# A change to a kernel

A Trainium2 kernel in raw Bass. Each change is traced through the code before it is run; then its result is given, and at the end why.

## The inputs

From the reference program:

~~~python
D_MODEL = 1024
BATCH = 1
SEQ = 256
DEPTH = 2
HEAD_DIM = 64
A_HEADS = 8
B_HEADS = 8
M_HEADS = 4
M_HEAD_DIM = 128
BRANCH_WIDTH = 512
N_BRANCH = 3
MOBA_BLOCK = 256
MOBA_TOPK = 3
IDX_HEADS = 8
IDX_DIM = 64
IDX_TOPK_MAX = 256
N_MEM = 256
ROPE_THETA = 500000.0
ROT_FRACTION = 4
Q_BLOCK = 128
RMS_EPS = 1e-6
IN_WIDTHS = (
    BRANCH_WIDTH, BRANCH_WIDTH, BRANCH_WIDTH, BRANCH_WIDTH,
    BRANCH_WIDTH, BRANCH_WIDTH, BRANCH_WIDTH, BRANCH_WIDTH,
    IDX_HEADS * IDX_DIM, IDX_DIM, IDX_HEADS,
    BRANCH_WIDTH, BRANCH_WIDTH,
    N_BRANCH * D_MODEL,
)
IN_COLS = sum(IN_WIDTHS)
GLA_HEADS = 4
GLA_WIDTH = GLA_HEADS * HEAD_DIM
GLA_GATE_RANK = 16
GLA_TAU = 16.0
GLA_CHUNK = 64
RWKV_HEADS = 4
RWKV_WIDTH = RWKV_HEADS * HEAD_DIM
RWKV_DECAY_RANK = 64
RWKV_ICLR_RANK = 64
RWKV_VRES_RANK = 32
RWKV_GATE_RANK = 160
RWKV_GN_EPS = 64e-5
NSA_HEADS = 8
NSA_KV_HEADS = 2
NSA_WIDTH = NSA_HEADS * HEAD_DIM
NSA_KV_WIDTH = NSA_KV_HEADS * HEAD_DIM
NSA_CMP_BLOCK = 32
def setup_inputs(seed=0):
    out = dict(first_inputs(seed))
    for name, value in second_inputs(seed + 1).items():
        if name != "x":
            out[name + "_2"] = value
    return out
def setup_inputs(seed=0):
    import zlib
    import numpy as np
    out = dict(_drawn_inputs(seed))
    spreads = {}
    factors = {'norm_g': 3.803,
     'mem_norm_g': 8.0,
     'final_g': 2.699,
     'gla_w_a2_2': 3.524,
     'gla_b_a_2': 8.0,
     'gla_ln_w_2': 7.358,
     'gla_ln_b_2': 8.0,
     'rwkv_mu_vres_2': 3.957,
     'rwkv_w2_2': 8.0,
     'rwkv_a0_2': 8.0,
     'rwkv_v0_2': 8.0,
     'rwkv_k_k_2': 40.163,
     'rwkv_k_a_2': 6.683,
     'rwkv_ln_w_2': 8.0,
     'rwkv_ln_b_2': 33.752,
     'nsa_pos_k_2': 64.0,
     'nsa_pos_v_2': 47.053}
    for name, (base, spread) in spreads.items():
        noise = np.random.default_rng([zlib.crc32(name.encode()), seed]).standard_normal(out[name].shape)
        drawn = base * np.exp(spread * noise) if base else spread * noise
        out[name] = jnp.asarray(drawn.astype(out[name].dtype))
    for name, factor in factors.items():
        out[name] = (out[name] * factor).astype(out[name].dtype)
    return out
~~~

## The kernel

This version passes the check below. Parts that the changes do not touch are left out, as marked.

~~~python
from contextlib import ExitStack
import numpy as np
import concourse.bass as bass
from concourse import mybir
P = 128
F32 = mybir.dt.float32
F32R = mybir.dt.float32r
ALU = mybir.AluOpType
ACT = mybir.ActivationFunctionType
AX_X = mybir.AxisListType.X
D = 1024
S = 256
# ... lines 13 to 15 left out
HALF = 512
BR = 512
HD = 64
# ... lines 19 to 22 left out
AQ, AK, AV, AG, BQ, BK, BV, BG, IQ = [BR * i for i in range(9)]
# ... lines 24 to 55 left out
    def done(self, ins, signal=None):
# ... lines 57 to 64 left out
class Weights:
# ... lines 66 to 72 left out
        self.to = {}
# ... lines 74 to 117 left out
    def high(self, act, upto):
        while self.to_split < len(self.items) and self.to_split <= upto:
# ... lines 120 to 127 left out
            self.nc.scalar.copy(self.part(i, 0)[:, 0:nk, 0:w], self.raw(i)[:, 0:nk, 0:w]).then_inc(self.hi_ready.sem, 1)
# ... lines 129 to 194 left out
    def read(self, eng, use, layer=None):
# ... lines 196 to 204 left out
    def empty(self, lane, ins, use, layer=None):
        i, n = self.at(use, layer), len(self.aps)
        c = self.emptied[i % n]
        c.n = i // n
        lane.done(ins, c)
# ... lines 210 to 222 left out
class Places:
    def __init__(self, ctx, nc):
        self.ctx, self.nc, self.offset = ctx, nc, {}
    def __call__(self, name, shape):
        self.offset[name] = -(-self.nc.sbuf_base // 32) * 32
        return self.ctx.enter_context(self.nc.sbuf_tensor(name, shape, F32))
    def over(self, name, place, shape, skip=0):
        return self.nc.alloc_sbuf_tensor_at(name, shape, F32R, offset=self.offset[place] + 4 * skip)
class Chip:
    def __init__(self, ctx, nc):
        def sb(name, shape, dtype=F32):
            return ctx.enter_context(nc.sbuf_tensor(name, shape, dtype))
# ... lines 235 to 291 left out
def first_layers(ctx, nc, chip, A, W, PJ, TP, layers=DEPTH):
    with ExitStack() as place:
        sb = Places(place, nc)
        H = sb("H", [P, NT, IN1])
# ... lines 296 to 355 left out
        for l in range(layers):
# ... lines 357 to 360 left out
            if True:
# ... lines 362 to 386 left out
                def _(pe):
# ... lines 388 to 392 left out
                    def hi_of(T):
                        return lambda k, t: T[:, k, t * P:(t + 1) * P]
# ... lines 395 to 527 left out
                def _(act):
                    lane = act_lane
                    if l == 0:
                        for i in range(4):
                            b = TP.read(act, ("mem", i))
                            lane.done(nc.scalar.copy(chip.memT[:, 2 * i:2 * i + 2, :], turned(b)), mem_cp)
# ... lines 534 to 581 left out
                    for k in range(max(len(LATE_PARTS), len(GROUPS1) + 2)):
# ... lines 583 to 592 left out
                        if k == len(LATE_PARTS) - 1:
                            for i in range(6):
                                b = TP.read(act, ("y", i))
                                lane.done(nc.scalar.copy(ysT[:, 2 * i:2 * i + 2, :], turned(b)), y_hi)
# ... lines 597 to 599 left out
                        if 0 <= a - 1 < len(ATT):
# ... lines 601 to 605 left out
                            lane.done(nc.scalar.copy(PT[:, (a - 1) % 2, 0:nk].rearrange("p k j s -> p (k j s)"),
# ... lines 607 to 620 left out
                    def m_high(h):
                        for i in (2 * h, 2 * h + 1):
                            b = TP.read(act, ("m", i))
                            lane.done(nc.scalar.copy(hT[:, 2 * i:2 * i + 2, :], turned(b)), m_hi)
# ... lines 625 to 641 left out
                def _(dve):
# ... lines 643 to 648 left out
                    def memory_first():
                        for i in range(4):
# ... lines 651 to 653 left out
                            lane.done(v.tensor_tensor(mn_hi[:, two, :], turned(b),
                                                      gv[:, 0, KC + 2 * i:KC + 2 * i + 2].unsqueeze(2).to_broadcast([P, 2, S]), ALU.mult))
# ... lines 656 to 676 left out
                    for i in range(4):
                        b = TP.read(dve, ("h", i))
                        lane.done(v.tensor_tensor(hT[:, 2 * i:2 * i + 2, :], turned(b),
                                                  gv[:, l, 2 * i:2 * i + 2].unsqueeze(2).to_broadcast([P, 2, S]), ALU.mult))
# ... lines 681 to 687 left out
                    def rope(c0, nh):
                        X = H[:, :, c0:c0 + nh * HD].rearrange("p t (h d) -> p t h d", d=HD)
# ... lines 690 to 694 left out
                        lane.done(v.tensor_tensor(a_, X[:, :, :, 0:16], C.unsqueeze(2).to_broadcast([P, NT, nh, 16]), ALU.mult))
                        lane.done(v.tensor_tensor(b_[:, :, :, 0:8], X[:, :, :, 8:16],
                                                  Sn[:, :, 0:8].unsqueeze(2).to_broadcast([P, NT, nh, 8]), ALU.mult))
                        lane.done(v.tensor_tensor(b_[:, :, :, 8:16], X[:, :, :, 0:8],
                                                  Sn[:, :, 8:16].unsqueeze(2).to_broadcast([P, NT, nh, 8]), ALU.mult))
                        lane.settle()
                        lane.done(v.tensor_tensor(X[:, :, :, 0:16], a_, b_, ALU.add), roped)
# ... lines 702 to 738 left out
                    def output(a):
# ... lines 740 to 746 left out
                        TP.empty(lane, v.tensor_tensor(H[:, t, c0:c0 + 4 * dv].rearrange("p (a b d) -> p b a d", a=2, b=2),
                                                       b[:, 0:4 * dv].rearrange("p (b a d) -> p b a d", a=2, b=2),
                                                       rden[:, a, :].rearrange("p (b a) -> p b a", a=2).unsqueeze(3)
                                                       .to_broadcast([P, 2, 2, dv]), ALU.mult), ("o", a))
                    for k in range(len(GROUPS1) + 2):
# ... lines 752 to 764 left out
                        elif a < len(ATT):
# ... lines 766 to 773 left out
                            else:
                                bias = (chip.cbias if kind == "a" else bbias)[:, t, 0:nk].unsqueeze(1).to_broadcast([P, 4, nk])
# ... lines 776 to 830 left out
                    for h in range(2):
                        half = slice(h * HALF, (h + 1) * HALF)
                        for t in range(NT):
                            b = PJ.read(dve, (("out", h), t))
                            xs = x[:, t, half]
                            PJ.empty(lane, v.tensor_tensor(xs, b[:, :], xs, ALU.add), (("out", h), t))
                            if last_layer:
                                lane.settle()
                                lane.done(v.tensor_tensor(xg[:, t, half], xs, fg[:, half], ALU.mult), xg_ok)
# ... lines 840 to 855 left out
CH = 64
# ... lines 857 to 899 left out
def second_layers(ctx, nc, chip, A, out, W, PJ, TP, NB_, CB, units_banks, ST, OB, layers=DEPTH):
    with ExitStack() as place:
        sb = Places(place, nc)
        x, xT, masks = chip.x, chip.xT, chip.masks
        H = sb("H2", [P, NT, IN2])
# ... lines 905 to 931 left out
        NS = H[:, :, HALF:2 * HALF]
        DD = [H[:, :, HALF + kv * S:HALF + (kv + 1) * S] for kv in range(2)]
        KPt = H[:, :, NQ:NQ + HALF]
        VT = H[:, :, NKC:NKC + S]
        Us = H[:, :, GG:GG + S]
        Y = H[:, :, GQ:GQ + HALF]
        PTf = LD[:, 0:2, :]
        Wb, Qb = (EE[:, n:n + 2, :].rearrange("p c (u d) -> p (c u) d", d=CH) for n in (0, 2))
        SP = [sb("SP", [P, 4, P]), LD[:, 2:4, :].rearrange("p a (b n) -> p (a b) n", b=2)]
        gate = sb("gate", [P, NT, 24])
        fst = sb("fst", [P, 3, NT])
        junk = EP.rearrange("p a s -> p (a s)")
        st = sb("st2", [P, 4, 16])
        nmx = sb("nmx2", [P, len(SUMS2), 4])
        den = sb("den2", [P, len(SUMS2), 4])
        fac = sb("fac2", [P, len(SUMS2), 4])
        nmc, dnc, fcc = (sb(n, [P, NT, 8]) for n in ("nmxc", "denc", "facc"))
        bn = sb("bn", [P, NT, 2, 6])
        mv = sb("mv", [P, NT, 2])
        top_of = {}
        def carve(part, shape):
            n = int(np.prod(shape))
            o = top_of.get(part, 0)
            top_of[part] = o + n
            assert o + n <= 10240, part
            names = "abcd"[:len(shape)]
            return arena[:, o:o + n].rearrange(f"p ({' '.join(names)}) -> p {' '.join(names)}", **dict(zip(names, shape)))
        SC = carve("rec", [8, P])
        PN = carve("rec", [2, 2, S])
        RB, RK = carve("rec", [8, P]), carve("rec", [8, P])
        qT = carve("rec", [4, S])
        KT = carve("rec", [2, S])
        TT, T_, LA, AK = (carve("rec", [8, P]) for _ in range(4))
        ra, rb = (u.rearrange("p (t w) n -> p t (w n)", t=NT) for u in (T_, LA))
        x_lo = sb.over("x_low", "arena", [P, KC, S])
        x1_lo = sb.over("x1_low", "FT", [P, KC, S])
        carve("ffn", [FC, S])
        aT = sb.over("aT", "arena", [P, FC, S])
        ln = carve("ffn", [4, D])
        sg = EE.rearrange("p (t c) s -> p t (c s)", t=2)
        scb, ptb, ob = chip.bank(4), chip.bank(5), chip.bank(0)
        ev, before = {}, {}
        def E(name):
            if name not in ev:
                ev[name] = Count(ctx, nc, "e_" + name)
            return ev[name]
        act_lane = Lane(ctx, nc, nc.scalar, "act2")
        dve_lane = Lane(ctx, nc, nc.vector, "dve2")
        HEADS = [(par, c, t) for par in range(2) for c in range(2) for t in range(NT)]
        def turned(b, n=2):
            return b[:, 0:n * S].rearrange("p (c t) -> p c t", c=n)
        def both(b):
            return b[:, :].rearrange("p (c t) -> p c t", c=2)
        def heads(a):
            _, t, _, q = GROUPS2[a]
            return (range(4) if t == 0 else range(2 * q, 2 * q + 2)), P * (t + 1)
        def last_of(s):
# ... lines 989 to 994 stand in the diff
          XB, GB = units_banks[l]
          for u in (PJ, TP, NB_, CB, XB, GB, ST, OB, W):
              u.layer = L
          def ring_of(n):
              return XB if n < 3 else GB
          spare = [nc.alloc_sbuf_tensor_at(f"spare{l}_{n}", [P, 4 * HALF], F32,
                                           offset=chip.parts_at + 4 * 4 * HALF * ((W.kth[W.begin(("out_nsa", 0))] + n) % SPLIT))
                   for n in range(SPLIT)]
          VV = spare[1][:, 0:1024].rearrange("p (u n) -> p u n", u=8)
          gl = [spare[1][0:2 * NC, 1024 + 512 * n:1536 + 512 * n] for n in range(2)]
          pc = spare[2][:, 0:256].rearrange("p (t h n) -> p t h n", t=NT, h=8)
          pcf = spare[2][:, 0:256].rearrange("p (t m) -> p t m", t=NT)
          PTc = spare[2][:, 256:512].rearrange("p (t m) -> p t m", t=NT)
          vblk = spare[2][:, 512:1024].rearrange("p (h d) -> p h d", h=8)
          tmp = spare[2][:, 1024:1536]
          kblk = spare[2][:, 1536:1568]
          HIDk = spare[2][:, 1568:1632].rearrange("p (f m) -> p f m", f=2)
          HIDv = spare[2][:, 1632:1888].rearrange("p (f b m) -> p f b m", f=2, b=4)
          sm = spare[3][:, 0:1024].rearrange("p (a n) -> p a n", a=2)
          PT = spare[3][:, 1024:2048].rearrange("p (a n) -> p a n", a=2)
          def head_cols(g, n):
              return slice(64 * g, 64 * g + 64), n
          if True:
            block = Engines(nc)
            @block.sync
            def _(sp):
                def small(m):
                    for dst, src in ((vec[:], A["vec2"][m]), (sw[:], A["smallw"][m]), (posT[:], A["pos"][m]),
                                     (w2k[:, :, 0:HD], A["nsa_wk2_2"][m].rearrange("(c p) d -> p c d", p=P)),
                                     (w2k[:, :, HD:P], A["nsa_wk2_2"][m].rearrange("(c p) d -> p c d", p=P)),
                                     (w2v[:], A["nsa_wv2_2"][m].rearrange("(c p) d -> p c d", p=P))):
                        sp.dma_start(dst, src).then_inc(E("small_in").sem, 16)
                if l == 0:
                    W.load(sp, W.begin(("in", 1)))
                    small(0)
                W.load(sp, W.begin(("gt", 3)))
                if l < layers - 1:
                    sp.wait_ge(*E("x1").at(NT))
                    small(l + 1)
                W.load(sp, W.end(("dn", 1)) + 1)
                if l == layers - 1:
                    rows = out.rearrange("(t p) d -> p t d", p=P)
                    for t in range(NT):
                        sp.wait_ge(E("x2").sem, NT * l + t + 1)
                        sp.dma_start(rows[:, t, :], x[:, t, :]).then_inc(E("out_written").sem, 16)
                    sp.wait_ge(E("out_written").sem, 16 * NT)
            @block.tensor
            def _(pe):
                def turn(use, srcs):
                    b = TP.fill(pe, use)
                    for k, src in enumerate(srcs):
                        ins = pe.transpose(b[:, k * P:(k + 1) * P], src, chip.ident[:])
                    TP.full(ins)
                def product(s, hi, lo, apart=0, parts_in=lambda n: None, first=lambda n: None):
                    n_items = W.end(s) - W.begin(s) + 1
                    for n in range(n_items - apart):
                        first(n)
# ... lines 1052 to 1055 left out
                def by_feature(T):
                    return lambda k, t: T[:, k, t * P:(t + 1) * P]
# ... lines 1058 to 1081 left out
                def units(use, par, X, R, ring=XB):
                    b = ring.fill(pe, (use, par))
                    r = slice(64 * par, 64 * par + 64)
                    for n in range(4):
                        c, t = n // 2, n % 2
                        ins = pe.matmul(b[:, n, :], X[r, c, t * P:(t + 1) * P], R[r, c, t * P:(t + 1) * P], start=True, stop=True)
# ... lines 1088 to 1253 left out
                def four(use, par, X, R):
                    b = XB.fill(pe, (use, par))
                    for u in range(4):
                        ins = pe.matmul(b[:, u, :], X[:, 4 * par + u, :], R[:, 4 * par + u, :], start=True, stop=True)
                    XB.full(ins)
                def turn_four(use, par, X):
                    b = XB.fill(pe, (use, par))
                    for u in range(4):
                        ins = pe.transpose(b[:, u, :], X[:, 4 * par + u, :], chip.ident[:])
                    XB.full(ins)
                def turn_back(n):
                    for par in range(2):
                        XB.taken(pe, (("X", n - 1), par))
                        turn_four(("T", n), par, TT)
                def across(n):
                    for par in range(2):
                        four(("V", n), par, LA, TT)
                def inverse(n):
                    for par in range(2):
                        XB.taken(pe, (("V", n), par))
                        XB.taken(pe, (("T", n), par))
                        four(("X", n), par, T_, VV)
# ... lines 1276 to 1282 left out
                def first_guess():
                    b = TP.fill(pe, ("W",))
                    TP.taken(pe, ("vt",))
                    XB.taken(pe, ("AK", 1))
                    for u, (par, c, t) in enumerate(HEADS):
                        ins = pe.matmul(b[:, u * CH:(u + 1) * CH], AK[:, u, :], VT[:, t, (2 * c + par) * HD:(2 * c + par + 1) * HD],
# ... lines 1289 to 1293 left out
                def outputs(t):
                    b = ST.fill(pe, ("Y", t))
                    TP.taken(pe, ("U", 2 * t + 1))
                    for c in range(2):
                        for par in range(2):
                            u, h = 4 * par + 2 * c + t, 2 * c + par
                            pe.matmul(b[:, h * HD:(h + 1) * HD], SC[:, u, :], H[:, t, GV + h * HD:GV + (h + 1) * HD],
# ... lines 1301 to 1353 left out
                for par in range(2):
                    XB.taken(pe, ("BA", par))
                    turn_four(("X", 0), par, LA)
# ... lines 1357 to 1399 left out
                for par in range(2):
                    XB.taken(pe, (("X", LEVELS - 1), par))
                b = TP.fill(pe, ("Q",))
                TP.drained(pe, ("W",))
                for u in range(8):
                    ins = pe.matmul(b[:, u * CH:(u + 1) * CH], TT[:, u, :], Wb[:, u, :], start=True, stop=True)
                TP.full(ins)
                for par in range(2):
                    b = XB.fill(pe, ("P", par))
                    for n in range(4):
                        c, t = n // 2, n % 2
                        ins = pe.matmul(b[:, n, :], BAt[:, t, 256 + c * P:256 + (c + 1) * P], TT[:, 4 * par + n, :],
                                        start=True, stop=True)
                    XB.full(ins)
                XB.drained(pe, ("P", 1))
# ... lines 1415 to 1484 left out
            def _(act):
                lane = act_lane
                sc = nc.scalar
                def x_high(t):
                    for i in range(2):
                        b = TP.read(act, ("x", t, i))
                        lane.done(sc.copy(xT[:, 4 * i:4 * i + 4, t * P:(t + 1) * P], b.rearrange("p (c n) -> p c n", c=4)), E("x_high"))
# ... lines 1492 to 1517 left out
                def taken_in(out, b, t):
                    if l == 0:
                        return sc.activation(out, b, ACT.Copy, scale=fst[:, 0, t:t + 1])
                    return sc.copy(out, b)
                def take_in(j):
                    c0, w = COLS2[j]
                    for t in range(NT):
                        b = PJ.read(act, (("in", j), t))
                        if j == 6:
                            lane.done(taken_in(DD[1][:, t].rearrange("p (g a d) -> p g a d", g=2, a=2),
                                               b[:, 0:P].rearrange("p (g d) -> p g d", g=2).unsqueeze(2).to_broadcast([P, 2, 2, HD]), t))
# ... lines 1529 to 1587 left out
                act.wait_ge(*E("cum_r").at(1))
                lane.done(sc.activation(EP[:, 2:4, :], CUM[:, 2:4, :], ACT.Exp, scale=-E_HALF), E("exps"))
                lane.done(sc.activation(EN[:, :, :], CUM[:, 2:4, :], ACT.Exp, scale=E_HALF), E("exps"))
                lane.done(sc.activation(EE[:, 2:4, :], EE[:, 2:4, :], ACT.Exp, scale=-E_HALF), E("exps"))
                if l:
                    sigmoid_of("mv", BON, V_V0)
                b = TP.read(act, ("mg",))
                TP.empty(lane, sc.copy(GT[:, :, :], both(b)), ("mg",))
                casts(("in", 4), 3)
                for t in range(NT):
                    b = NB_.read(act, (("in", 4), t))
                    lane.done(taken_in(H[:, t, 2048:NKC], b[:, 0:K_AT], t), E("gg_in"))
                casts(("in", 5), 0)
                act.wait_ge(*E("az").at(1))
                lane.done(sc.activation(GQt[:, :, :], GQt[:, :, :], ACT.Exp))
                lane.settle()
                lane.done(sc.activation(GQt[:, :, :], GQt[:, :, :], ACT.Ln, bias=1.0), E("lnz"))
                casts(("in", 5), 1)
                features(8)
                casts(("in", 5), 2)
                act.wait_ge(*E("cum_g").at(1))
                lane.done(sc.activation(EP[:, 0:2, :], CUM[:, 0:2, :], ACT.Exp, scale=1.0 / 16), E("exps"))
                lane.done(sc.activation(EE[:, 0:2, :], EE[:, 0:2, :], ACT.Exp, scale=1.0 / 16), E("exps"))
                casts(("in", 5), 3)
                casts(("in", 6), 0)
                b = TP.read(act, ("kt",))
                TP.empty(lane, sc.copy(KT[:, :, :], both(b)), ("kt",))
                lane.done(sc.copy(TT[:, :, :], chip.ident[:].unsqueeze(1).to_broadcast([P, 8, P])), E("eye"))
                for i in range(2):
                    b = TP.read(act, ("q", i))
                    TP.empty(lane, sc.copy(qT[:, 2 * i:2 * i + 2, :], turned(b)), ("q", i))
                act.wait_ge(*E("kkn").at(1))
                lane.done(sc.activation(TM, FT[:, F_GG:F_GG + 2, :], ACT.Sigmoid), E("gg_sig"))
                take_in(6)
                lane.settle()
                lane.done(sc.activation(gate[:, :, :], H[:, :, NGT:NGT + 24], ACT.Sigmoid), E("gate"))
                def exps(a):
                    hs, nk = heads(a)
                    s = SUMS2.index(GROUPS2[a][:3])
                    act.wait_ge(*E("mx").at(a + 1))
                    for n, h in enumerate(hs):
                        p = sm[:, a % 2, n * nk:(n + 1) * nk]
                        lane.done(sc.activation(p, p, ACT.Exp, bias=nmx[:, s, h:h + 1], accum_out=den[:, s, h:h + 1]),
                                  E("p") if h == hs[-1] else None)
                def turned_p(a):
                    act.wait_ge(*E("pt_full").at(a + 1))
                    if a >= 2:
                        act.wait_ge(*E("o_full").at(a - 1))
                    lane.done(sc.copy(PT[:, a % 2, :], ptb[:, :]), E("pt"))
                def nsa(a):
                    if 0 <= a - 1 < G2:
                        turned_p(a - 1)
                    if a < G2:
                        exps(a)
                def decayed(n):
                    act.wait_ge(*E("pd").at(n + 1))
                    lane.done(sc.activation(PN[:, n % 2], PN[:, n % 2], ACT.Exp, scale=1.0 / 16), E("pe"))
# ... lines 1645 to 1655 stand in the diff
                exps(0)
                decayed(0)
                turned_back(1)
                across(1)
                turned_back(2)
                across(2)
                act.wait_ge(*E("ge_in").at(1))
                lane.done(sc.activation(gl[0], gl[0], ACT.Sigmoid, scale=2.0 * 0.7978845608028654), E("ge_sig"))
                decayed(1)
                turned_p(0)
                turned_back(3)
                across(3)
                exps(1)
                kept(("kp", 0), KPt[:, 0])
                kept(("kp", 1), KPt[:, 1])
                decayed(2)
                turned_p(1)
                turned_back(4)
                across(4)
                exps(2)
                kept(("ba", 0), BAt[:, 0])
                kept(("ba", 1), BAt[:, 1])
                b = TP.read(act, ("vt",))
                TP.empty(lane, sc.copy(VT, both(b)), ("vt",))
                turned_p(2)
                turned_back(5)
                across(5)
                exps(3)
                kept(("W",), Wb.rearrange("p u d -> p (u d)"))
                decayed(3)
                turned_p(3)
                kept(("Q",), Qb.rearrange("p u d -> p (u d)"))
                for par in range(2):
                    r = slice(64 * par, 64 * par + 64)
                    b = XB.read(act, ("P", par))
                    XB.empty(lane, sc.copy(PTf[r, :, :].rearrange("p c s -> p (c s)"), b[r, :, :].rearrange("p u n -> p (u n)")), ("P", par))
                exps(4)
                for k, n in enumerate(("ln1_w_2", "ln1_b_2", "ln2_w_2", "ln2_b_2")):
                    act.dma_start(ln[:, k, :], A[n][l].partition_broadcast(P)).then_inc(E("ln_in").sem, 16)
                nsa(5)
                def state_decay(i):
                    ST.taken(act, ("D", i - 1))
                    for c in (2, 3, 0, 1):
                        lane.done(sc.activation(SP[(i + 1) % 2][:, c, :], SP[i % 2][:, c, :], ACT.Copy,
                                                scale=EP[:, c, i * CH + CH - 1:i * CH + CH]), E("decayed") if c == 1 else None)
                def between(i):
                    r = slice(64 * (i % 2), 64 * (i % 2) + 64)
                    b = TP.read(act, ("I", i))
                    TP.empty(lane, sc.copy(Y[r, i // 2, :], b[r, :]), ("I", i))
                state_decay(1)
                decayed(4)
                between(1)
                state_decay(2)
                nsa(6)
                between(2)
                decayed(5)
                between(3)
# ... lines 1713 to 1717 left out
                lane.done(sc.copy(spare[2][:, 256:512], ptb[:, 0:S]), E("pt"))
# ... lines 1719 to 1724 left out
                for i in range(2):
                    b = TP.read(act, ("n", i))
                    lane.done(sc.copy(OT[:, 4 + 2 * i:6 + 2 * i, :], turned(b)), E("n_high"))
# ... lines 1728 to 1735 left out
                for k in range(2):
# ... lines 1737 to 1740 left out
                    def x1_high(t):
                        for i in range(2):
                            b = TP.read(act, ("x1", t, i))
                            lane.done(sc.copy(xT[:, 4 * i:4 * i + 4, t * P:(t + 1) * P], b.rearrange("p (c n) -> p c n", c=4)),
# ... lines 1745 to 1755 left out
                    if k == 0:
                        x1_high(1)
                        def turned_acts(j):
                            c0, w = FCOLS[j]
                            for i in range(c0 // 256, (c0 + w) // 256):
                                b = TP.read(act, ("a", i))
                                lane.done(sc.copy(aT[:, 2 * i:2 * i + 2, :], turned(b)), E("a_high"))
# ... lines 1763 to 1780 left out
            def _(dve):
# ... lines 1782 to 1815 left out
                def roped(j, t, c0, n, col, e):
# ... lines 1817 to 1822 left out
                    X, a_, b_ = by_head(b[:, c0:c0 + n]), by_head(ra[:, t, 0:n]), by_head(rb[:, t, 0:n])
                    cos, sin = (chip.rope2[:, t, k, :].unsqueeze(1) for k in range(2))
                    lane.settle()
                    for out, u, w, d in ((a_, X, cos, slice(0, HD)), (b_[:, :, 0:32], X[:, :, 32:64], sin, slice(0, 32)),
                                         (b_[:, :, 32:64], X[:, :, 0:32], sin, slice(32, 64))):
                        w = w[:, :, d].to_broadcast([P, nh, d.stop - d.start])
# ... lines 1829 to 1833 left out
                    if j == 4:
                        a4, b4 = (u[:, 0:2].unsqueeze(2).to_broadcast([P, 2, 2, HD]) for u in (a_, b_))
# ... lines 1836 to 1847 left out
                def chunked(u):
                    return u.rearrange("p c (k t) -> p c k t", t=CH)
                def summed(c0):
# ... lines 1851 to 1854 left out
                    tt(chunked(EE[:, c0:c0 + 2, :]), cv[:, :, :, CH - 1:CH].to_broadcast([P, 2, 4, CH]), cv, ALU.subtract,
# ... lines 1856 to 1860 left out
                ts(omm[:, :], vec[:, V_MU:V_MU + 10], -1.0, 1.0, ALU.mult, ALU.add, E("omm"))
                shift(0)
                shift(1)
                lane.settle()
                for c in range(2):
                    ts(KK[:, c, :], FT[:, F_K + c, :], vec[:, V_KK + c:V_KK + c + 1], None, ALU.mult, settle=False, e=E("kk") if c else None)
                shift(2)
                shift(3)
                shift(4)
                TP.taken(dve, ("mw",))
                summed(2)
                TP.taken(dve, ("ma",))
                for c in range(2):
                    ts(BB[:, c, :], IC[:, c, :], 1.0, vec[:, V_KA + c:V_KA + c + 1], ALU.subtract, ALU.mult, settle=False)
                stt(Kn, BB[:, :, :], 1.0, Kn, ALU.add, ALU.mult)
                TP.taken(dve, ("kn",))
                ts(TM, TM, 1e-12, None, ALU.max)
                lane.settle()
                lane.done(v.reciprocal(TM, TM))
                tt(KK[:, :, :], KK[:, :, :], TM, ALU.mult, E("kkn"))
                tt(BB[:, :, :], KK[:, :, :], IC[:, :, :], ALU.mult)
                b = TP.read(dve, ("mz",))
                for c in range(2):
                    z, bias = b[:, c * S:(c + 1) * S], vec[:, V_BA + c:V_BA + c + 1]
                    lane.done(v.tensor_scalar(LD[:, c, :], z, bias, 0.0, ALU.add, ALU.min))
                    ins = v.tensor_scalar(GQt[:, c, :], z, bias, 0.0, ALU.add, ALU.max)
                    lane.done(ins) if c == 0 else TP.empty(lane, ins, ("mz",))
                tt(GQt[:, :, :], LD[:, 0:2, :], GQt[:, :, :], ALU.subtract, E("az"))
                dve.wait_ge(*E("exps").at(3))
                kc_, ep_ = (u.rearrange("p c (k t) -> p (c k) t", t=CH) for u in (KK[:, :, :], EP[:, 2:4, :]))
                stt(kc_[:, :, 1:CH], kc_[:, :, 1:CH], -1.0, ep_[:, :, 0:CH - 1], ALU.mult, ALU.mult)
                ts(kc_[:, :, 0:1], kc_[:, :, 0:1], -1.0, None, ALU.mult, settle=False)
                tt(BP[:, :, :], BB[:, :, :], EN[:, :, :], ALU.mult, E("tilde"))
                for t in range(NT):
                    roped(4, t, K_AT, 384, NKC, E("k_roped"))
                dve.wait_ge(*E("lnz").at(1))
                tt(LD[:, 0:2, :], LD[:, 0:2, :], GQt[:, :, :], ALU.subtract)
                summed(0)
                for t in range(NT):
                    roped(5, t, 0, 512, NQ, E("q_roped"))
                def blocks(kv, use):
                    b = TP.read(dve, (use,))
                    lane.settle()
                    for hf in range(2):
                        r = slice(64 * hf, 64 * hf + 64)
                        src = b[r, :].rearrange("p (g s) -> p g s", g=2)[:, :, 16 * hf:16 * hf + 16 * NC].rearrange("p g (c i) -> p i g c", i=16)
                        ins = v.tensor_tensor(BLK[kv][r].rearrange("p i (g c) -> p i g c", g=2), src,
                                              posT[r, kv, :].unsqueeze(2).unsqueeze(3).to_broadcast([64, 16, 2, NC]), ALU.add)
                        TP.empty(lane, ins, (use,)) if hf else lane.done(ins)
                def mask4(m):
                    return masks[:, m, :].unsqueeze(1).to_broadcast([P, 4, P])
                def masked(use, dst, m):
                    for par in range(2):
                        b = XB.read(dve, (use, par))
                        XB.empty(lane, v.tensor_tensor(half(dst, par), b, mask4(m), ALU.mult), (use, par))
                def joined(n):
# ... lines 1917 to 1923 stand in the diff
                    s = SUMS2.index((kind, t, g))
                    dve.wait_ge(*E("sc_full").at(a + 1))
                    if a >= 2:
                        dve.wait_ge(*E("pt_full").at(a - 1))
                    p = sm[:, a % 2, :].rearrange("p (s n) -> p s n", n=nk)
                    stt(p, scb.rearrange("p (s n) -> p s n", n=nk), 0.125, chip.cbias[:, t, 0:nk].unsqueeze(1).to_broadcast([P, HALF // nk, nk]),
                        ALU.mult, ALU.add, E("sc_read"))
                    lane.settle()
                    lane.done(v.tensor_reduce(nmx[:, s, hs[0]:hs[-1] + 1], p, AX_X, ALU.max, negate=True), E("mx"))
                def output(s):
                    kind, t, g = SUMS2[s]
                    dve.wait_ge(*E("o_full").at(last_of(SUMS2[s]) + 1))
                    dve.wait_ge(*E("p").at(last_of(SUMS2[s]) + 1))
                    f = fac[:, s, :]
                    lane.done(v.reciprocal(f, den[:, s, :]))
                    tt(f, f, gate[:, t, :].rearrange("p (h k) -> p h k", k=3)[:, 4 * g:4 * g + 4, 1 + kind], ALU.mult)
                    dst = NS[:, t, g * 256:(g + 1) * 256]
                    out = dst if kind == 0 else tmp[:, 0:256]
                    tt(out.rearrange("p (h d) -> p h d", d=HD), ob[:, 0:256].rearrange("p (h d) -> p h d", d=HD),
                       f.unsqueeze(2).to_broadcast([P, 4, HD]), ALU.mult, E("o_read"))
                    if kind:
                        tt(dst, dst, out, ALU.add)
                def nsa(a):
                    if a < G2:
                        soft(a)
                    if 0 <= a - 2 < G2 and last_of(GROUPS2[a - 2][:3]) == a - 2:
                        output(SUMS2.index(GROUPS2[a - 2][:3]))
                def gelu_in():
                    b = CB.read(dve, ("cmp", 1))[0:2 * NC, :]
                    lane.done(v.tensor_copy(gl[1], b))
                    lane.settle()
                    CB.empty(lane, v.tensor_tensor(gl[0], b, gl[1], ALU.mult), ("cmp", 1))
                    ts(gl[0], gl[0], 0.044715, 1.0, ALU.mult, ALU.add)
                    tt(gl[0], gl[0], gl[1], ALU.mult, E("ge_in"))
                def gelu_out():
                    dve.wait_ge(*E("ge_sig").at(1))
                    tt(gl[1], gl[1], gl[0], ALU.mult, E("gelu"))
                def compressed():
                    b = TP.read(dve, ("hd",))
                    lane.settle()
                    lane.done(v.tensor_copy(HIDk.rearrange("p f (g m) -> p f g m", g=2)[:, :, :, 0:NC],
                                            b[:, 0:4 * NC].rearrange("p (f g c) -> p f g c", f=2, g=2)))
                    for f in range(2):
                        ins = v.tensor_copy(HIDv[:, f, :, :].rearrange("p b (g m) -> p b g m", g=2)[:, :, :, 0:NC],
                                            b[:, (4 + 2 * f) * NC:(6 + 2 * f) * NC].rearrange("p (g c) -> p g c", g=2).unsqueeze(1)
                                            .to_broadcast([P, 4, 2, NC]))
                        lane.done(ins) if f == 0 else TP.empty(lane, ins, ("hd",))
                def compressed_kv():
                    b = TP.read(dve, ("kvc",))
                    lane.settle()
                    for g in range(2):
                        r, c = slice(64 * g, 64 * g + 64), slice(NB * g, NB * g + NB)
                        lane.done(v.tensor_copy(kblk[r, c], b[r, c]), E("kblk") if g else None)
                    TP.empty(lane, v.tensor_tensor(vblk, b[:, 2 * NB:2 * NB + HD].unsqueeze(1).to_broadcast([P, 8, HD]),
                                                   chip.own[:].unsqueeze(2).to_broadcast([P, 8, HD]), ALU.mult), ("kvc",))
                def block_soft():
                    dve.wait_ge(*E("sc_full").at(G2 + 1))
                    for t in range(NT):
                        stt(pc[:, t], scb[:, t * P:(t + 1) * P].rearrange("p (h n) -> p h n", h=8), 0.125,
                            chip.cmpb[:, t, :].unsqueeze(1).to_broadcast([P, 8, NB]), ALU.mult, ALU.add, E("sc_read") if t else None, settle=False)
                    lane.settle()
                    lane.done(v.tensor_reduce(nmc[:, :, :], pc, AX_X, ALU.max))
                    tt(pc, pc, nmc[:, :, :].unsqueeze(3).to_broadcast([P, NT, 8, NB]), ALU.subtract, E("mxc"))
                def block_sums():
                    dve.wait_ge(*E("pc_exp").at(1))
                    lane.done(v.tensor_reduce(dnc[:, :, :], pc, AX_X, ALU.add))
                    lane.settle()
                    lane.done(v.reciprocal(fcc[:, :, :], dnc[:, :, :]))
                    for t in range(NT):
                        f = fcc[:, t, :].rearrange("p (c g) -> p c g", g=2)
                        tt(f, f, gate[:, t, :].rearrange("p (g c k) -> p c g k", g=2, k=3)[:, :, :, 0], ALU.mult, settle=t == 0)
                    for t in range(NT):
                        ts(fcc[:, t, :], fcc[:, t, :], chip.rowv[:, t:t + 1], None, ALU.mult, settle=t == 0)
                def block_output(t):
                    dve.wait_ge(*E("o_full").at(G2 + t + 1))
                    tt(tmp.rearrange("p (h d) -> p h d", d=HD), ob.rearrange("p (h d) -> p h d", d=HD),
                       fcc[:, t, :].unsqueeze(2).to_broadcast([P, 8, HD]), ALU.mult, E("o_read"))
                    dst = NS[:, t, :].rearrange("p (g c d) -> p c g d", g=2, c=4)
                    tt(dst, dst, tmp.rearrange("p (c g d) -> p c g d", c=4, g=2), ALU.add, E("ns"))
                def level(n, u):
                    w = 1 << n
                    return u.rearrange("p c (k h t) -> p (c k) h t", h=2, t=w)
                def parts(n):
                    return [level(n, u) for u in (PN[:, n % 2], CUM[:, 0:2, :], FT[:, F_GQ:F_GQ + 2, :], FT[:, F_GK:F_GK + 2, :])]
                def decays(n):
                    w = 1 << n
                    pn, cu, _, _ = parts(n)
                    mid = cu[:, :, 0, w - 1:w].to_broadcast([P, S // w, w])
                    if n >= 2:
                        ring_of(n - 1).wait_filled(dve, (("g", n - 1), 1))
                    tt(pn[:, :, 0, :], mid, cu[:, :, 0, :], ALU.subtract)
                    tt(pn[:, :, 1, :], cu[:, :, 1, :], mid, ALU.subtract, E("pd"), settle=False)
                def gla(n):
                    if n < LEVELS:
                        pn, _, q_, k_ = parts(n)
                        dve.wait_ge(*E("pe").at(n + 1))
                        tt(pn[:, :, 0, :], pn[:, :, 0, :], k_[:, :, 0, :], ALU.mult)
                        tt(pn[:, :, 1, :], pn[:, :, 1, :], q_[:, :, 1, :], ALU.mult, E("pn"), settle=False)
                    if n + 1 < LEVELS:
                        decays(n + 1)
                    lane.settle()
                    for par in range(2):
                        b = ring_of(n).read(dve, (("g", n), par))
# ... lines 2027 to 2033 stand in the diff
                    if l == 0:
                        lane.done(v.tensor_copy(Vf, Vn), E("v_mixed"))
                    else:
                        TP.taken(dve, ("mv",))
                        tt(Vf, Vf, Vn, ALU.subtract)
                        tt(Vf, Vf, BON[:, :, :], ALU.mult)
                        tt(Vn, Vn, Vf, ALU.add, E("v_mixed"))
                def bonus():
                    b = TP.read(dve, ("bn",))
                    lane.settle()
                    TP.empty(lane, v.tensor_tensor(BON[:, :, :], both(b), Vn, ALU.mult), ("bn",))
                blocks(0, "kc")
                tt(Kf, Kn, EN[:, :, :], ALU.mult, E("k_tilde"))
                masked("BA", LA, M_BELOW)
                PJ.wait_filled(dve, (("in", 6), 1))
                nsa(0)
                blocks(1, "vc")
                masked("AK", AK, M_STRICT)
                dve.wait_ge(*E("eye").at(1))
                joined(0)
                decays(0)
                for c in range(2):
                    stt(TM2[:, c, :], FT[:, F_R + c, :], vec[:, V_RK + c:V_RK + c + 1], FT[:, F_K + c, :], ALU.mult, ALU.mult,
                        E("rkr"), settle=False)
                tt(Rn, Rn, EP[:, 2:4, :], ALU.mult, E("r_tilde"))
                joined(1)
                dve.wait_ge(*E("exps").at(5))
                tt(KP[:, 0:2, :], FT[:, F_GK:F_GK + 2, :], EE[:, 0:2, :], ALU.mult)
                tt(GQt[:, :, :], FT[:, F_GQ:F_GQ + 2, :], EP[:, 0:2, :], ALU.mult, settle=False)
                tt(BB[:, :, :], BB[:, :, :], EE[:, 2:4, :], ALU.mult, settle=False)
                tt(Kn, Kn, EE[:, 2:4, :], ALU.mult, E("kp"))
                lane.done(v.memset(HIDk, 0.0))
                lane.done(v.memset(HIDv.rearrange("p f b m -> p (f b m)"), 0.0))
                lane.done(v.memset(kblk, 0.0))
                gelu_in()
                masked("RB", RB, M_INCL)
                joined(2)
                gla(0)
                nsa(1)
                gelu_out()
                joined(3)
                gla(1)
                nsa(2)
                values_mixed()
                joined(4)
                masked("RK", RK, M_INCL)
                bonus()
                nsa(3)
                compressed()
                joined(5)
                compressed_kv()
                gla(2)
                nsa(4)
                dve.wait_ge(*E("gg_sig").at(1))
                tt(FT[:, F_GG:F_GG + 2, :], FT[:, F_GG:F_GG + 2, :], TM, ALU.mult)
                lane.done(v.memset(SP[1][:, :, :], 0.0))
                lane.done(v.memset(Y[0:64, 0, :], 0.0))
# ... lines 2091 to 2095 left out
                def centre(t):
# ... lines 2097 to 2104 left out
                    tt(yv, yv, mean.unsqueeze(2).to_broadcast([P, 8, HD]), ALU.subtract)
# ... lines 2106 to 2113 left out
                def scale(t):
# ... lines 2115 to 2118 left out
                    tt(yv, yv, inv.unsqueeze(2).to_broadcast([P, 8, HD]), ALU.mult, E("normed"))
# ... lines 2120 to 2251 left out
def layout(inputs):
# ... lines 2253 to 2257 left out
    tok = np.arange(S).reshape(NT, P).T
    a["cbias"] = np.where(np.arange(S)[None, None, :] <= tok[:, :, None], 0.0, NEG).astype(np.float32)
    def rope(theta, half):
        inv = np.float32(theta) ** (-np.arange(half, dtype=np.float32) / np.float32(half))
# ... lines 2262 to 2305 left out
    a["masks"] = np.ascontiguousarray(np.stack(m, axis=1).astype(np.float32))
    a["reset"] = np.repeat((np.arange(S)[None] % 64 != 0).astype(np.float32), P, axis=0)
    return {k: a[k] for k in USED}
USED = ["x", "mem", "vec1", "w_in", "w_mem_kv", "w_branch", "w_out", "ident", "cbias", "rope1", "final_g", "rope2", "vec2",
        "smallw", "pos", "nsa_wk1_2", "nsa_wk2_2", "nsa_wv1_2", "nsa_wv2_2", "w_in_2", "w_out_2", "ffn_w_gate_2", "ffn_w_up_2",
        "ffn_w_down_2", "ln1_w_2", "ln1_b_2", "ln2_w_2", "ln2_b_2", "cmpb", "rowv", "ones", "masks", "reset", "own"]
def build(nc, A, out, first=DEPTH, second=DEPTH):
    with Scope() as ctx:
# ... lines 2314 to 2319 left out
        XB = [[Banks(ctx, nc, f"{n}{l}", [chip.bank(i).rearrange("p (u n) -> p u n", u=4) for i in b])
# ... lines 2321 to 2329 left out
        with ExitStack() as c1:
            c0 = -(-nc.sbuf_base // 32) * 32
            for n, shape in (("rope2", [P, NT, 2, HD]), ("cmpb", [P, NT, 16]), ("ones", [P, P]), ("masks", [P, 10, P]),
# ... lines 2333 to 2342 left out
        ctx.enter_context(nc.sbuf_tensor("consts", [P, KC * S + NT * 2 * 16], F32))
        chip.vfirst = ctx.enter_context(nc.sbuf_tensor("vfirst", [P, 2, S], F32))
        chip.rope2, chip.cmpb, chip.ones, chip.masks, chip.reset, chip.rowv, chip.own = (
            chip.const[n] for n in ("rope2", "cmpb", "ones", "masks", "reset", "rowv", "own"))
        second_layers(ctx, nc, chip, A, out, W, PJ, TP, NB_, CB, XB, ST, OB, second)
# ... lines 2348 to 2357 left out
~~~

## The check

Each version is built for the chip and then run in the instruction-level simulator with its race detector on. The run must end, and the outputs must be finite and agree with the reference within bounds. A version can fail by a data race, a semaphore race, a deadlock, NaN or inf, wrong values, a read of memory that it has not written, or a refusal by the build. The simulator fills memory that was never written with NaN and refuses most reads of bytes that still belong to an earlier tile.

## Change 1, to the kernel above

~~~diff
--- before.py
+++ after.py
@@ -989,6 +989,11 @@
             return max(a for a in range(G2) if GROUPS2[a][:3] == s)
         def half(u, par):
             return u[:, 4 * par:4 * par + 4, :]
+        def later(u, n, h=1):
+            return u.rearrange("p u (k h t) -> p u k h t", h=2, t=1 << n)[:, :, :, h, :]
+        def mask4_later(n):
+            m = masks[:, n, :].rearrange("p (k h t) -> p k h t", h=2, t=1 << n)[:, :, 1, :]
+            return m.unsqueeze(1).to_broadcast([P, 4, CH >> n, 1 << n])
         for l in range(layers):
           L = DEPTH + l
           ctx.next_layer()
@@ -1645,11 +1650,11 @@
                 def turned_back(n):
                     for par in range(2):
                         b = XB.read(act, (("T", n), par))
-                        XB.empty(lane, sc.copy(half(T_, par), b), (("T", n), par))
+                        XB.empty(lane, sc.copy(later(half(T_, par), n, 0), later(b, n, 0)), (("T", n), par))
                 def across(n):
                     for par in range(2):
                         b = XB.read(act, (("V", n), par))
-                        XB.empty(lane, sc.copy(half(VV, par), b), (("V", n), par))
+                        XB.empty(lane, sc.copy(later(half(VV, par), n), later(b, n)), (("V", n), par))
                 def kept(use, dst):
                     b = TP.read(act, use)
                     TP.empty(lane, sc.copy(dst, b[:, :]), use)
@@ -1917,7 +1922,7 @@
                     for par in range(2):
                         b = XB.read(dve, (("X", n), par))
                         lane.settle()
-                        XB.empty(lane, v.copy_predicated(half(TT, par), mask4(n).bitcast(mybir.dt.int32), b), (("X", n), par))
+                        XB.empty(lane, v.copy_predicated(later(half(TT, par), n), mask4_later(n).bitcast(mybir.dt.int32), later(b, n)), (("X", n), par))
                 def soft(a):
                     kind, t, g, _ = GROUPS2[a]
                     hs, nk = heads(a)
@@ -2027,7 +2032,7 @@
                         if n == 0:
                             ins = v.tensor_tensor(half(SC, par), b, mask4(M_EYE), ALU.mult)
                         else:
-                            ins = v.copy_predicated(half(SC, par), mask4(n - 1).bitcast(mybir.dt.int32), b)
+                            ins = v.copy_predicated(later(half(SC, par), n - 1), mask4_later(n - 1).bitcast(mybir.dt.int32), later(b, n - 1))
                         ring_of(n).empty(lane, ins, (("g", n), par))
                 def values_mixed():
                     Vf = chip.vfirst[:, :, :]
~~~

### Trace

1. The hunks, in order.
 - Hunk 1 adds `later(u, n, h)`, which selects the h-th half of every 2·2^n column block of a [P,4,128] view. It also adds `mask4_later(n)`, the same selection from `masks[:, n, :]`, broadcast over four units.
 - Hunk 2, `turned_back(n)`: ScalarE copies only the h=0 columns from the ("T", n) bank of XB into `T_`.
 - Hunk 3, `across(n)`: ScalarE copies only the h=1 columns from ("V", n) into `VV`, which is `spare[1][:, 0:1024]`.
 - Hunk 4, `joined(n)`: VectorE's predicated copy into `TT` covers only the h=1 columns.
 - Hunk 5, the `gla` branch for n ≥ 1: the same, into `SC`, with level n-1.
 - No semaphore, bank, tag or allocation changes.

2. Shapes. `half(T_, par)` is [P,4,128]. With `h=2, t=1<<n`, k = 128/2^(n+1).
 - n=0 gives [P,4,64,1], n=3 gives [P,4,8,8], and n=5 gives [P,4,2,32].
 - `mask4_later` broadcasts to `[P, 4, CH >> n, 1 << n]`: for n=0 [P,4,64,1], for n=3 [P,4,8,8], for n=5 [P,4,2,32]. All agree with the data views.
 - `masks` has ten planes and levels 0 to 5 use the first six. In hunk 5, n-1 runs over the same range if the GLA levels end at 6. The later `gla` calls are left out.

3. Operand legality. Each operand has dim 0 as its partitions and three free dims (u, k, t). Kept lines already give VectorE three free dims, such as `[P, 2, 4, CH]` in `summed`, and ScalarE `[P, 2, 2, HD]` in `take_in`. Each predicated copy has one PSUM data input, the other input (the mask) is in SBUF, and the elements are 4 bytes wide. The bitcast keeps the width. The Trainium skill gives no dimension limit for a predicated copy beyond its general 4-D operand layout, so a small build risk stays.

4. Which block does each level's mask pick? Its construction is left out, so the orientation must come from uses.
 - `turn_four(("X", 0), par, LA)` transposes LA, which is masked by `M_BELOW`. The level-0 result is therefore above the diagonal: row h=0, column h=1.
 - In ("Q",), `TT[:, u, :]` is the stationary operand, so out[m] = Σ_k TT[k,m]·Wb[k]. A causal result needs k ≤ m, so TT is upper triangular.
 - Level n thus adds rows of the early half and columns of the late half of each block. The columns that `later` drops have mask zero, where a predicated copy leaves the destination alone. Hunk 4 keeps the values of `TT`.

5. Does the same hold for SC? In `gla`, `k_` multiplies the h=0 half and `q_` the h=1 half. SC is the stationary operand in `outputs`, with source tokens on partitions and query tokens on columns, so sources are early and queries late. g(n) takes the decays of level n-1, and the edit uses n-1 in all three arguments. The n=0 branch writes SC in full with `M_EYE`, so columns skipped later have been written.

6. Does the product still receive what it needs? `inverse(n)` calls `four(("X", n), par, T_, VV)`: out[m,c] = Σ_k T_[k,m]·VV[k,c]. The consumer takes only m in h=0 and c in h=1.
 - Entry (m,c) uses column m of T_ and column c of VV, over all partitions k. Both copies cover all 128 partitions.
 - n=1: T_ columns 0,1,4,5,… and VV columns 2,3,6,7,… are fresh.
 - n=3: T_ 0–7, 16–23 and so on; VV 8–15, 24–31 and so on.
 - n=5: T_ 0–31 and 64–95; VV 32–63 and 96–127.
 - Stale columns reach only outputs that are masked out or not read. There is no mixing inside the contraction.

7. The matmul still reads all 128 columns of each. Are the stale T_ columns ever unwritten? `ra` is T_ seen as [P,2,512]. `roped(5, t, 0, 512, NQ, ...)` runs for both t, and its `a_` output is `ra[:, t, 0:512]`, so all 1024 columns are written through `arena` before the chain begins. The results are finite rope products. Ordering from VectorE to TensorE comes from `XB.taken(pe, ("BA", par))`, whose increment comes from VectorE after LA, the sibling of the rope scratch, is rewritten. Between them VectorE also settles: each `roped` call settles before it reuses the scratch. The last rope writes are followed by a dependent sum with `E("q_roped")`.

8. Are stale VV columns unwritten? At n=1, columns 0,1,4,5,… of each unit have no writer among the printed lines under the `spare` name. `spare[1]` lies at `chip.parts_at` plus a slot of the weight ring, `(W.kth[...] + n) % SPLIT`. Those bytes held split weights, rewritten by `high` and its low counterpart throughout the first layers and this layer's input projections. They are therefore physically filled with finite numbers, provided full-size items have used the slot; the item table is left out. The allocation is a static overlay, with no pool release between, so a tile-ownership refusal has no evident trigger. It remains the main doubt.

9. Could that stale read race with the weight split? TensorE consumed the earlier item in the slot, after its ready semaphores, before the slot was lent out. The old full copy by ScalarE also needed the slot free. The next weights written there must already follow the last inverse, whose reads cover the same bytes as before. The wait lines in `Weights` are left out, but the reading footprint is the same as before.

10. WAR on T_ and VV across levels. `turn_back(n)` waits on `XB.taken(pe, (("X", n - 1), par))`, so the copy of T(n) follows X(n-1) being read, hence complete. V(n) comes from TT after the same joins. Smaller writes only shrink the set of conflicts. Partial PSUM reads still end in the same `XB.empty` increments, so the banks turn over at the same counts.

11. Does garbage give NaN or inf on the way? Rope values times a weight-sized stale column, summed over 128 terms, stay far from overflow. From level 2, VV's stale columns contain some earlier fresh results, also finite. PSUM is overwritten with `start=True`, so garbage does not accumulate.

12. Weighing. No certain fault appears. The riskiest new access is the matmul's read of VV columns that `across(1)` no longer writes. It rests on the weight ring having filled those bytes, and `later(b, n)` in the predicated copy keeps those columns out of `TT`. Second is the builder's view of the predicated copy with three free dims. The forecast is a pass.

Verdict before the run: it passes the check (chance of passing: 79 in 100).

### Result

The version read memory that it had not written, or went out of bounds.

~~~text
RuntimeError: Attempt to read data for sbuf tensor spare0_1_7035 (id: 86) accessed memory that's potentially conflicting with
  - parts (line 234, 
~~~

## Trying a fix

The message, cut after "(line 234, ", refuses a read through `spare0_1_7035` (id 86) of bytes still owned by `parts`. Line 234 belongs to `parts`: it is the return of `sb` in `Chip`. `spare0_1` is `spare[1]` at l = 0, and `VV` is its first 1024 columns. At n = 1, `across` in hunk 3 now writes only columns 2, 3, 6, 7, ... of each unit. Then `four(("X", n), par, T_, VV)` streams all 128 columns, including 0, 1, 4, 5, ..., which `spare0_1` never wrote. Old finite weights there do not transfer ownership. A repair must write every `VV` column through `spare` before `inverse(1)`, in both layers. `across(1)` already has the bank, the order and the semaphore for that. `T_` needs nothing: the rope scratch fills its columns through `arena`.

~~~diff
--- before.py
+++ after.py
@@ -1655,5 +1655,6 @@
                     for par in range(2):
                         b = XB.read(act, (("V", n), par))
-                        XB.empty(lane, sc.copy(later(half(VV, par), n), later(b, n)), (("V", n), par))
+                        dst, src = (half(VV, par), b) if n == 1 else (later(half(VV, par), n), later(b, n))
+                        XB.empty(lane, sc.copy(dst, src), (("V", n), par))
                 def kept(use, dst):
                     b = TP.read(act, use)
~~~

The two copies of `across(1)` write all eight units of `VV` from banks that `four` fills completely, so each later read finds bytes of `spare`. Levels 2 to 5 keep the narrow copy and the counts stay. `TT` begins as a full identity and `SC` as a full masked write, so neither has the same slip. The risk left is a fault hidden behind this one: the view shapes of the predicated copies, or the order of the older `T_` columns. Chance of passing: 88 in 100.

The patched version passed the check.

The run confirms that level 1's full copy in `across` removes the refusal, and that the other narrowed copies, `T_` included, pass beside it. It does not show them safe one by one, and the patched version was not run on a chip. The patch cures the fault and adds no wait. It gives up hunk 3's narrowing at n = 1. The sentence before the run that a repair must write every `VV` column was too strict: by the printed code, a product in `inverse` that takes only the h=1 columns of `VV` would not read the unwritten bytes either, and `joined` reads no other columns of its result. That version was not run.

## Why change 1 failed

The rule that decides the case comes from the check's text: most reads are refused while the bytes still belong to an earlier tile, whatever finite values they hold. Before the change, the full-width copy into `half(VV, par)` at level 1 gave every column to the `spare` tensor before the first product read it. Levels 2 to 5 may write only part, because the rest then holds older V data of the same tensor.

On a chip the verdict should be harmless (not run). By the code, a column of the moving operand reaches only the same output column, and `later(b, n)` in `joined` never reads those columns. So the first full write satisfies the ownership rule; the results that are used do not change.

The trace in hindsight. Step 8 went wrong. It found the exact bytes, "columns 0,1,4,5,… of each unit have no writer among the printed lines under the `spare` name", and then closed with "a tile-ownership refusal has no evident trigger", reasoning that a static overlay has no pool release. The refusal in the check's text asks whose bytes they still are and needs no release. The printed `alloc_sbuf_tensor_at` at `chip.parts_at`, the full-width `R[:, 4 * par + u, :]` and level 1 as the first printed writer of `VV` were enough to see it. Finite numbers in the bytes answer only the NaN question.

Step 12 repeated the error by resting the pass on the weight ring having filled those bytes. Step 7's conclusion on `T_` holds: the patched version leaves the narrow `T_` copy in place and passes. Step 6's column arithmetic also stands.

To carry over. When a copy into a tensor laid over another tensor's bytes is narrowed, check for each later read that the writes made under the new name before it, taken together, cover every column that it reads, even columns whose results are discarded.
